# Final layer norm tail: more rows normalised wholly on the vector engine, with reordered statistics and matching Pool waits

A Trainium2 kernel in raw Bass, reviewed for correctness before it was run.

## The reference

~~~python
import jax
import jax.numpy as jnp
from jax import lax
import numpy as np
D_MODEL = 1024
BATCH = 1
SEQ = 1024
DEPTH = 2
GRID_W = 64
CTX_LEN = 256
RET_HEADS = 8
RET_DK = 64
RET_DV = 64
QK_WIDTH = RET_HEADS * RET_DK
RET_WIDTH = RET_HEADS * RET_DV
CONV_CH = 512
CONV_WIDTH = 31
MIX_WIDTH = RET_WIDTH + CONV_CH
D_FF = 4 * D_MODEL
CHUNK = 128
ROPE_BASE = 10000.0
LN_EPS = 1e-5
DEEPNORM_ALPHA = (2 * DEPTH) ** 0.25
DEEPNORM_BETA = (8 * DEPTH) ** -0.25
Q_OFF = 0
K_OFF = Q_OFF + QK_WIDTH
V_OFF = K_OFF + QK_WIDTH
G_OFF = V_OFF + RET_WIDTH
A_OFF = G_OFF + RET_WIDTH
B_OFF = A_OFF + CONV_CH
IN_WIDTH = B_OFF + CONV_CH
kernel_name = 'hybrid_retention_conformer_dit'
def layer_norm(x, w, b):
    xf = x.astype(jnp.float32)
    mu = jnp.mean(xf, axis=-1, keepdims=True)
    var = jnp.mean(jnp.square(xf - mu), axis=-1, keepdims=True)
    y = (xf - mu) * lax.rsqrt(var + LN_EPS)
    return (y * w.astype(jnp.float32) + b.astype(jnp.float32)).astype(x.dtype)
def modulate(h, shift, scale):
    return h * (1.0 + scale) + shift
def adaln(cond, w_ada, b_ada):
    return jnp.split(jax.nn.silu(cond) @ w_ada + b_ada, 6, axis=-1)
def rope_tables(n):
    rows = n // GRID_W
    row = jnp.repeat(jnp.arange(rows, dtype=jnp.float32), GRID_W)
    col = jnp.tile(jnp.arange(GRID_W, dtype=jnp.float32), rows)
    n_freq = RET_DK // 4
    inv = ROPE_BASE ** (-jnp.arange(n_freq, dtype=jnp.float32) / n_freq)
    ang = jnp.concatenate([row[:, None] * inv, col[:, None] * inv], axis=-1)
    return jnp.cos(ang), jnp.sin(ang)
def apply_rope(t, cos, sin):
    c = cos.astype(t.dtype)
    s = sin.astype(t.dtype)
    t1 = t[..., 0::2]
    t2 = t[..., 1::2]
    return jnp.stack([t1 * c - t2 * s, t1 * s + t2 * c], axis=-1).reshape(t.shape)
def split_heads(t, d):
    b, n, _ = t.shape
    return t.reshape(b, n, RET_HEADS, d).transpose(0, 2, 1, 3)
def flip_seq(t):
    return t[:, :, ::-1]
def retention_scan(q, k, v, log_gamma, s0):
    b, h, n, _ = q.shape
    dv = v.shape[-1]
    nc = n // CHUNK
    lg = log_gamma.astype(jnp.float32)[:, None]
    idx = jnp.arange(CHUNK, dtype=jnp.float32)
    diff = idx[:, None] - idx[None, :]
    intra = jnp.where(diff >= 0, jnp.exp(lg[:, :, None] * jnp.maximum(diff, 0.0)), 0.0)
    q_dec = jnp.exp(lg * (idx + 1.0))
    k_dec = jnp.exp(lg * (CHUNK - 1.0 - idx))
    c_dec = jnp.exp(lg * CHUNK)
    def chunks(t):
        return t.astype(jnp.float32).reshape(b, h, nc, CHUNK, t.shape[-1]).transpose(2, 0, 1, 3, 4)
    def step(s, qkv):
        qc, kc, vc = qkv
        scores = jnp.einsum('bhid,bhjd->bhij', qc, kc) * intra
        o = (jnp.einsum('bhij,bhjv->bhiv', scores, vc)
             + jnp.einsum('bhid,bhdv->bhiv', qc * q_dec[..., None], s))
        s = s * c_dec[..., None] + jnp.einsum('bhjd,bhjv->bhdv', kc * k_dec[..., None], vc)
        return s, o
    s_fin, o = lax.scan(step, s0.astype(jnp.float32), (chunks(q), chunks(k), chunks(v)))
    return o.transpose(1, 2, 0, 3, 4).reshape(b, h, n, dv), s_fin
def final_state(k, v, log_gamma):
    length = k.shape[2]
    lg = log_gamma.astype(jnp.float32)[:, None]
    w = jnp.exp(lg * (length - 1.0 - jnp.arange(length, dtype=jnp.float32)))
    return jnp.einsum('bhjd,bhjv->bhdv', k.astype(jnp.float32) * w[..., None], v.astype(jnp.float32))
def retention_readout(o, g, gn_w, gn_b):
    mu = jnp.mean(o, axis=-1, keepdims=True)
    var = jnp.mean(jnp.square(o - mu), axis=-1, keepdims=True)
    on = (o - mu) * lax.rsqrt(var + LN_EPS)
    b, h, n, dv = on.shape
    on = on.transpose(0, 2, 1, 3).reshape(b, n, h * dv)
    on = (on * gn_w.astype(jnp.float32) + gn_b.astype(jnp.float32)).astype(g.dtype)
    return jax.nn.silu(g) * on
def conformer_conv(a, gate, conv_w, conv_b, ln_w, ln_b):
    u = a * jax.nn.sigmoid(gate)
    u = lax.conv_general_dilated(
        u, conv_w[:, None, :], window_strides=(1,),
        padding=[(CONV_WIDTH // 2, CONV_WIDTH // 2)],
        dimension_numbers=('NWC', 'WIO', 'NWC'),
        feature_group_count=CONV_CH) + conv_b
    return jax.nn.silu(layer_norm(u, ln_w, ln_b))
def mixer_output(o_ret, p, gn_w, gn_b, conv_w, conv_b, cln_w, cln_b, w_out):
    ret = retention_readout(o_ret, p[..., G_OFF:A_OFF], gn_w, gn_b)
    conv = conformer_conv(p[..., A_OFF:B_OFF], p[..., B_OFF:IN_WIDTH], conv_w, conv_b, cln_w, cln_b)
    return jnp.concatenate([ret, conv], axis=-1) @ w_out
def mlp_sublayer(h, shift, scale, gate, w1, w2, ln_w, ln_b):
    y = jnp.square(jax.nn.relu(modulate(h, shift, scale) @ w1)) @ w2
    return layer_norm(DEEPNORM_ALPHA * h + gate * y, ln_w, ln_b)
def setup_inputs(seed: int = 0) -> dict:
    key = jax.random.key(seed)
    ks = jax.random.split(key, 22)
    f32 = jnp.float32
    def nrm(k, shape, s):
        return jax.random.normal(k, shape, f32) * s
    base_rate = jnp.log(-jnp.log1p(-(2.0 ** (-5.0 - jnp.arange(RET_HEADS, dtype=f32)))))
    v_scale = jnp.ones((IN_WIDTH,), f32).at[V_OFF:G_OFF].set(DEEPNORM_BETA)
    return {
        'x': nrm(ks[0], (BATCH, SEQ, D_MODEL), 1.0),
        'c': nrm(ks[1], (BATCH, D_MODEL), 1.0),
        'ctx': nrm(ks[2], (BATCH, CTX_LEN, D_MODEL), 1.0),
        'c_ctx': nrm(ks[3], (D_MODEL,), 1.0),
        'w_ada': nrm(ks[4], (DEPTH, D_MODEL, 6 * D_MODEL), 0.5 * D_MODEL ** -0.5),
        'b_ada': nrm(ks[5], (DEPTH, 6 * D_MODEL), 0.01),
        'w_in': nrm(ks[6], (DEPTH, D_MODEL, IN_WIDTH), D_MODEL ** -0.5) * v_scale,
        'ret_log_rate_fwd': base_rate + nrm(ks[7], (DEPTH, RET_HEADS), 0.1),
        'ret_log_rate_bwd': base_rate + nrm(ks[8], (DEPTH, RET_HEADS), 0.1),
        'ret_gn_w': 1.0 + nrm(ks[9], (DEPTH, RET_WIDTH), 0.02),
        'ret_gn_b': nrm(ks[10], (DEPTH, RET_WIDTH), 0.02),
        'conv_w': nrm(ks[11], (DEPTH, CONV_WIDTH, CONV_CH), CONV_WIDTH ** -0.5),
        'conv_b': nrm(ks[12], (DEPTH, CONV_CH), 0.02),
        'conv_ln_w': 1.0 + nrm(ks[13], (DEPTH, CONV_CH), 0.02),
        'conv_ln_b': nrm(ks[14], (DEPTH, CONV_CH), 0.02),
        'w_out': nrm(ks[15], (DEPTH, MIX_WIDTH, D_MODEL), DEEPNORM_BETA * MIX_WIDTH ** -0.5),
        'ln1_w': 1.0 + nrm(ks[16], (DEPTH, D_MODEL), 0.02),
        'ln1_b': nrm(ks[17], (DEPTH, D_MODEL), 0.02),
        'w_ff1': nrm(ks[18], (DEPTH, D_MODEL, D_FF), D_MODEL ** -0.5),
        'w_ff2': nrm(ks[19], (DEPTH, D_FF, D_MODEL), DEEPNORM_BETA * D_FF ** -0.5),
        'ln2_w': 1.0 + nrm(ks[20], (DEPTH, D_MODEL), 0.02),
        'ln2_b': nrm(ks[21], (DEPTH, D_MODEL), 0.02),
    }
def reference(x, c, ctx, c_ctx, w_ada, b_ada, w_in, ret_log_rate_fwd, ret_log_rate_bwd,
              ret_gn_w, ret_gn_b, conv_w, conv_b, conv_ln_w, conv_ln_b, w_out,
              ln1_w, ln1_b, w_ff1, w_ff2, ln2_w, ln2_b):
    n = x.shape[1]
    cos, sin = rope_tables(n)
    zero_state = jnp.zeros((x.shape[0], RET_HEADS, RET_DK, RET_DV), jnp.float32)
    for l in range(DEPTH):
        last = l == DEPTH - 1
        sh1, sc1, g1, sh2, sc2, g2 = [t[:, None, :] for t in adaln(c, w_ada[l], b_ada[l])]
        csh1, csc1, cg1, csh2, csc2, cg2 = adaln(c_ctx, w_ada[l], b_ada[l])
        lg_f = -jnp.exp(ret_log_rate_fwd[l])
        lg_b = -jnp.exp(ret_log_rate_bwd[l])
        hc = modulate(ctx, csh1, csc1)
        if last:
            pkv = hc @ w_in[l][:, K_OFF:G_OFF]
            kc = split_heads(pkv[..., :QK_WIDTH], RET_DK)
            vc = split_heads(pkv[..., QK_WIDTH:], RET_DV)
            s_f = final_state(kc, vc, lg_f)
            s_b = final_state(flip_seq(kc), flip_seq(vc), lg_b)
        else:
            pc = hc @ w_in[l]
            qc = split_heads(pc[..., Q_OFF:K_OFF], RET_DK)
            kc = split_heads(pc[..., K_OFF:V_OFF], RET_DK) * (RET_DK ** -0.5)
            vc = split_heads(pc[..., V_OFF:G_OFF], RET_DV)
            oc_f, s_f = retention_scan(qc, kc, vc, lg_f, zero_state)
            oc_b, s_b = retention_scan(flip_seq(qc), flip_seq(kc), flip_seq(vc), lg_b, zero_state)
            mix_c = mixer_output(oc_f + flip_seq(oc_b), pc, ret_gn_w[l], ret_gn_b[l],
                                 conv_w[l], conv_b[l], conv_ln_w[l], conv_ln_b[l], w_out[l])
        p = modulate(x, sh1, sc1) @ w_in[l]
        q = apply_rope(split_heads(p[..., Q_OFF:K_OFF], RET_DK), cos, sin)
        k = apply_rope(split_heads(p[..., K_OFF:V_OFF], RET_DK), cos, sin) * (RET_DK ** -0.5)
        v = split_heads(p[..., V_OFF:G_OFF], RET_DV)
        o_f, _ = retention_scan(q, k, v, lg_f, s_f)
        o_b, _ = retention_scan(flip_seq(q), flip_seq(k), flip_seq(v), lg_b, s_b)
        mix_x = mixer_output(o_f + flip_seq(o_b), p, ret_gn_w[l], ret_gn_b[l],
                             conv_w[l], conv_b[l], conv_ln_w[l], conv_ln_b[l], w_out[l])
        x = layer_norm(DEEPNORM_ALPHA * x + g1 * mix_x, ln1_w[l], ln1_b[l])
        x = mlp_sublayer(x, sh2, sc2, g2, w_ff1[l], w_ff2[l], ln2_w[l], ln2_b[l])
        if not last:
            ctx = layer_norm(DEEPNORM_ALPHA * ctx + cg1 * mix_c, ln1_w[l], ln1_b[l])
            ctx = mlp_sublayer(ctx, csh2, csc2, cg2, w_ff1[l], w_ff2[l], ln2_w[l], ln2_b[l])
    return x
_drawn_inputs = setup_inputs
def setup_inputs(seed=0):
    import zlib
    import numpy as np
    out = dict(_drawn_inputs(seed))
    spreads = {}
    factors = {'b_ada': 6.312,
     'ret_log_rate_fwd': 22.648,
     'ret_log_rate_bwd': 22.712,
     'ret_gn_w': 41.925,
     'ret_gn_b': 41.938,
     'conv_b': 8.0,
     'conv_ln_w': 34.129,
     'conv_ln_b': 34.402}
    for name, (base, spread) in spreads.items():
        noise = np.random.default_rng([zlib.crc32(name.encode()), seed]).standard_normal(out[name].shape)
        drawn = base * np.exp(spread * noise) if base else spread * noise
        out[name] = jnp.asarray(drawn.astype(out[name].dtype))
    for name, factor in factors.items():
        out[name] = (out[name] * factor).astype(out[name].dtype)
    return out
~~~

## The kernel before

This version passed the check below.

Parts that the change does not touch are left out, as marked.

~~~python
from contextlib import ExitStack
import numpy as np
import concourse.bass as bass
from concourse import mybir
from concourse.alu_op_type import AluOpType as ALU
F32 = mybir.dt.float32
F32R = mybir.dt.float32r
ACT = mybir.ActivationFunctionType
AX = mybir.AxisListType
P = 128
D = 1024
KT = D // P
DEPTH = 2
CTX_TILES, LAT_TILES = 2, 8
NT = CTX_TILES + LAT_TILES
NTOK = NT * P
HEADS, DK = 8, 64
PAIRS = HEADS // 2
CONV = 512
TAPS = 31
REACH = TAPS // 2
FF = 4 * D
IN_WIDTH = 6 * 512
GRID_W = 64
EPS = 1e-5
ALPHA = float((2 * DEPTH) ** 0.25)
K_SCALE = DK ** -0.5
UNIT = 1024
BLK = 256
NBLK = FF // BLK
RING = 6
IN_UNITS, OUT_UNITS = 24, 8
LAYER_UNITS = IN_UNITS + OUT_UNITS + 4 * NBLK
UT = REACH + CTX_TILES * P + 2 * REACH + LAT_TILES * P + REACH
def tiles_of(layer):
    return list(range(0 if layer < DEPTH - 1 else CTX_TILES, NT))
def chunks_of(layer):
    lat = [(CTX_TILES, 4), (CTX_TILES + 4, 4)]
    return ([(0, CTX_TILES)] if layer < DEPTH - 1 else []) + lat
def run_order(layer, i):
    runs = list(range(len(chunks_of(layer))))
    return runs[1:] + runs[:1] if layer == 0 and i else runs
GROUPS = [("AB", 0), ("AB", 1), ("Q", 0), ("AB", 2), ("Q", 1), ("AB", 3), ("Q", 2), ("Q", 3)]
IN_HALVES = (3,)
UNIT_OF = {group: sum(2 if kind == "AB" else 4 for kind, _ in GROUPS[:i]) for i, group in enumerate(GROUPS)}
PROJ_BANKS = 3
DEEP = 4
ADA_FIRST = 2
ADA_OWN = list(range(ADA_FIRST, 6))
ADA_PIECES_FIRST = ADA_FIRST * KT
ADA_PIECES_OWN = len(ADA_OWN) * KT
def conv_chain(layer):
    lat = len(chunks_of(layer)) - 2
    return [(tap, r) for r in (*range(lat, lat + 2), *range(lat)) for tap in range(TAPS)]
def high_by_scalar(layer, which, j):
    if which == 0:
        return layer == 1 and (j < 4 or j % 2 == 1)
    return j % 2 == 1
def high_by_vector(layer, which, steps):
    return sum(not high_by_scalar(layer, which, j) for j in range(steps))
def whole_by_vector(layer, ln, j):
    return ln == "ln2" and j >= len(tiles_of(layer)) - (2 if layer == DEPTH - 1 else 1)
def last_kind(group):
    return "G" if group[1] in IN_HALVES else "Q"
F_ORDER = list(range(NT))
B_ORDER = [*range(CTX_TILES - 1, -1, -1), *range(NT - 1, CTX_TILES - 1, -1)]
def tile_order(p):
    return B_ORDER if p % 2 else F_ORDER
def item_order(layer, p):
    return [t for t in tile_order(p + 1) if t in tiles_of(layer)]
def mix_in_plan(layer):
    tiles = tiles_of(layer)
    runs = len(chunks_of(layer))
    steps = []
    for kind, i in GROUPS:
        if kind == "AB":
            steps += [(half, i, r) for r in run_order(layer, i) for half in "BA"]
        elif i in IN_HALVES:
            steps += [("K", i, t) for t in tile_order(i)] + [("G", i, t) for t in item_order(layer, i)]
        else:
            steps += [(kind, i, t) for t in tile_order(i)]
    def last_step(u):
        group = max((g for g in GROUPS if UNIT_OF[g] <= u), key=UNIT_OF.get)
        kind = last_kind(group) if group[0] == "Q" else "BA"[u - UNIT_OF[group]]
        return max(n for n, st in enumerate(steps) if st[:2] == (kind, group[1]))
    loads = [(u, 0 if u < RING else last_step(u - RING)) for u in range(4, IN_UNITS + 4)]
    chain = conv_chain(layer)
    group_end = {last_step(UNIT_OF[g] + (1 if g[0] == "AB" else 3)) for g in GROUPS}
    plan, evacs, posts, ready = [], list(range(len(steps))), [i for i, st in enumerate(steps) if st[0] in "QKG"], []
    scored, valued, evac_at, taps = set(), set(), {}, []
    keyed, asked, scans = set(), set(), [[(p, k) for p in range(PAIRS) for k in range(1, NT)] for _ in range(2)]
    items = [(p, t) for p in range(PAIRS) for t in item_order(layer, p)]
    n = 0
    pieces = [(s, k) for s in (() if layer else ADA_OWN) for k in range(KT)]
    finished, stored, pause, consumed, fetches = [], [], 3, False, [5]
    def load_units(count):
        for u, _ in loads[:count]:
            plan.append(("load", u))
            if u < IN_UNITS + 3:
                fetches.append(u + 2)
        del loads[:count]
    def freed_early(u, since, n):
        in_pair = u >= RING and any(g[0] == "Q" and 0 <= u - RING - UNIT_OF[g] < 3 for g in GROUPS)
        return since < n or (since == n and in_pair)
    while n < len(steps) or posts or len(valued) < PAIRS * len(tiles) or pieces or finished or stored:
# ... lines 106 to 128 left out
        else:
            late = n > len(steps) + 1
            following = [x for x in ready if x not in scored][:1]
            for x in following:
                plan.append(("scores", *x, late))
# ... lines 134 to 137 left out
        while evacs and evacs[0] <= n:
            kind, p, t = steps[evacs[0]]
            if kind in "QK" and p and t in tiles and (p - 1, t) not in valued:
                break
            if kind == "A":
# ... lines 143 to 159 left out
        for d, order in enumerate((F_ORDER, B_ORDER)):
            while scans[d]:
                p, j = scans[d][0]
                if (p, order[j - 1]) not in keyed or p and order[j] in tiles and (p - 1, order[j]) not in valued:
                    break
                plan.append(("scan", p, d, j))
# ... lines 166 to 200 left out
        n += 1
    assert not taps and not loads
    return steps, plan
def step_counts(layer, steps):
    tiles = tiles_of(layer)
    def before(counted):
        return [sum(counted(*st) for st in steps[:i]) for i in range(len(steps) + 1)]
    return {
        "B": before(lambda kind, i, t: kind == "B"),
# ... lines 210 to 230 left out
def layer_counts(l):
    n = len(tiles_of(l))
    runs = len(chunks_of(l))
    conv_steps, q_tiles, ret_steps = 4 * runs, PAIRS * NT, PAIRS * n
    roped, turned = q_tiles + len(IN_HALVES) * n, ret_steps + len(IN_HALVES) * n
    t_in, t_mlp = (1 + runs if l else runs) * KT, runs * KT
    hidden, shares = 2 * runs * NBLK, 2 * n * NBLK
    each = {
        1: "kdec_done mask_arg mask_exp zero_set",
        2: "dec_op one_added",
        n: "scaled cvt_done cnorm cn_var cn_pow conv_aff gn_cent gn_var gn_pow gn_norm mix_a mixtr_done "
           "cn_shift mix_hi mix_lo silu_g sq_done ln_var ln_pow ln_shift ln_act ln1_done ln2_var ln2_pow",
        n // 2: "ln_x ln_own",
    }
    counts = {name: k for k, names in each.items() for name in names.split()}
    counts.update(
# ... lines 247 to 251 left out
        z_done=2 * n, z_read=2 * n)
    whole = sum(whole_by_vector(l, "ln2", j) for j in range(n))
    for name in "ln2_shift ln2_act ln2_done".split():
        counts[name] = n - whole
    counts["ln2_whole"] = whole
    for name, odd in (("ln2_own", 0), ("ln2_x", 1)):
        counts[name] = sum(j % 2 == odd and not whole_by_vector(l, "ln2", j) for j in range(n))
    for name in "v_ready vdec_done u_evac".split():
        counts[name] = q_tiles
    for name in "evac_q qd_done sd_done score_done prob_done val_done comb_a comb_b comb_done".split():
        counts[name] = ret_steps
    for name in "h_done relu_done h_sq h_high h_split".split():
        counts[name] = hidden
    for name in "y_done y_gated y_read".split():
        counts[name] = shares
    pairs = {"g_st": 8 * ret_steps, "o_st": 8 * ret_steps}
    pairs["res_in"] = 8 * n
    return counts, pairs
def build(nc, x, c, ctx, c_ctx, w_ada, b_ada, w_in, rate_f, rate_b, gn_w, gn_b, conv_w, conv_b,
          cln_w, cln_b, w_out, ln1_w, ln1_b, w_ff1, w_ff2, ln2_w, ln2_b, const_cols, const_rope, out):
    es = ExitStack()
    with es:
        es.enter_context(nc.allow_non_contiguous_dma(reason="small per-channel columns"))
        def sb(name, shape, dt=F32):
            return es.enter_context(nc.sbuf_tensor(name, shape, dt))
        def sem(name):
            return es.enter_context(nc.semaphore(name))
        ada_d = nc.dram_tensor("ada_rows", (DEPTH, 2, 6 * D), F32, kind="Internal").ap()
        o_d = nc.dram_tensor("retention_rows", (DEPTH, NTOK, 512), F32, kind="Internal").ap()
        g_d = nc.dram_tensor("gate_rows", (DEPTH, NTOK, 512), F32, kind="Internal").ap()
        cv_d = nc.dram_tensor("conv_columns", (DEPTH, 4, P, NTOK), F32, kind="Internal").ap()
        x_d = nc.dram_tensor("residual_rows", (LAT_TILES * P, D), F32, kind="Internal").ap()
        X_WORDS, W_WORDS, H_WORDS, SLOTS = 2 * KT * NTOK, 4 * UNIT, 2 * NTOK, 2 * UNIT
        with nc.sbuf_tensor("plain_words", [P, X_WORDS + 2 * W_WORDS + 2 * H_WORDS], F32) as plain:
# ... lines 286 to 293 left out
        KEEP, Y_SIZE = 664, 6400
        WORK = KEEP + NT * D + Y_SIZE
# ... lines 296 to 329 left out
        XA = KEEP
        YA = XA + NT * D
        X = work[:, XA:YA].rearrange("p (t d) -> p t d", d=D)
# ... lines 333 to 367 left out
        H_AT = X_WORDS + 2 * W_WORDS
        ada_half = [plain[:, at + SLOTS:at + H_WORDS] for at in (H_AT, H_AT + H_WORDS)]
        ada_b = [work[:, WORK - 2 * P:WORK], plain[:, ADA_PIECES_FIRST * D:ADA_PIECES_FIRST * D + 2 * P]]
        banks = [es.enter_context(nc.psum_tensor(f"bank{i}", [P, 512], F32)) for i in range(8)]
# ... lines 372 to 389 left out
        S = {name: sem(name) for name in counts}
# ... lines 391 to 402 left out
        BEFORE = [counted_before(l) for l in range(DEPTH)]
        PLANS = [mix_in_plan(l) for l in range(DEPTH)]
        COUNTS = [step_counts(l, PLANS[l][0]) for l in range(DEPTH)]
# ... lines 406 to 449 left out
        def unit_released(eng, l, u):
# ... lines 451 to 459 left out
            else:
# ... lines 461 to 463 left out
                else:
                    eng.wait_ge(S["z_done"], s0["z_done"] + (g + 1) * len(tiles_of(l)))
        def slot_free(eng, l, u):
            n_in = IN_UNITS + OUT_UNITS
            if u < RING:
                if l and u < 2:
                    eng.wait_ge(S["h_done"], BEFORE[l]["h_done"])
                elif l:
                    eng.wait_ge(S["y_done"], BEFORE[l - 1]["y_done"] + 2 * len(tiles_of(l - 1)) * NBLK)
            elif u < n_in:
                unit_released(eng, l, u - RING)
# ... lines 475 to 539 left out
        def last_block(l):
# ... lines 541 to 546 left out
            return seq
        def by_vector(ln, j):
            return j % 2 == 1
        def beside_ln1(l):
# ... lines 551 to 583 left out
        def norm2_ready(eng, l, j):
# ... lines 585 to 587 left out
            if j + 1 > before:
                eng.wait_ge(S["ln2_whole"], s0["ln2_whole"] + j + 1 - before)
        def ln_source_ready(eng, l, which, t_last):
            if which:
                eng.wait_ge(S["ln1_done"], BEFORE[l]["ln1_done"] + tiles_of(l).index(t_last) + 1)
            elif l:
                norm2_ready(eng, l - 1, tiles_of(l - 1).index(t_last))
# ... lines 595 to 610 left out
        def _(sp):
# ... lines 612 to 650 left out
            for l in range(DEPTH):
# ... lines 652 to 683 left out
                R = len(conv_ranges(l))
# ... lines 685 to 802 left out
        def _(pe):
# ... lines 804 to 813 left out
            def transpose_step(l, which, j):
# ... lines 815 to 819 left out
                if l and which == 0 and 0 < j < nb:
                    pe.wait_ge(S["y_read"], s0["y_read"] - 2 * len(tiles_of(l - 1)) + shares_read(l - 1, tr_bank(0, j)))
                if j >= nb:
                    pe.wait_ge(S["split_in"], s0["split_in"] + base + j - nb + 1)
# ... lines 824 to 826 left out
            for l in range(DEPTH):
# ... lines 828 to 973 left out
                HB, YB = 2 * len(chunks), 2 * n
                u0 = l * LAYER_UNITS + IN_UNITS + OUT_UNITS
                def hidden(b, ci, first, halves=(0, 1), groups=range(KT)):
                    t0, nt = chunks[ci]
                    for f in halves:
# ... lines 979 to 992 left out
                        if groups[-1] == KT - 1:
                            mm.then_inc(S["h_done"], 1)
                def share(b, first, pieces=None, tiles=range(n)):
                    for ti in tiles:
                        t = T[ti]
                        if pieces and ti == n // 2:
                            ada_visit(*pieces)
                        for half in range(2):
# ... lines 1001 to 1006 left out
                            if yi >= share_reuse(l, yi) or not first:
                                pe.wait_ge(S["y_read"], s0["y_read"] + b * YB + (yi - share_reuse(l, yi) + 1))
                            for f in range(2):
                                wc = slice(half * 512, (half + 1) * 512)
# ... lines 1011 to 1040 left out
                for kind, i in last_block(l):
                    if kind == "hidden":
                        hidden(NBLK - 1, i // 2, False, [i % 2])
                    else:
                        share(NBLK - 1, False, None, [i])
        @block.scalar
        def _(act):
            fetch(act, 0, unit_parts(0, 0))
            act.wait_ge(cond_in, 32)
            nc.scalar.activation(cond_s, cond, ACT.Silu).then_inc(cond_ready, 1)
            def normalise(l, ln, j):
                t = tiles_of(l)[j]
                act.wait_ge(S[ln + "_shift"], BEFORE[l][ln + "_shift"] + j + 1)
                nc.scalar.activation(X[:, t, :], X[:, t, :], ACT.Identity, bias=shift[:, j % 2, :], scale=rs[:, j % 2, :]).then_inc(S[ln + "_act"], 1)
            def load(l, u):
                split_high(act, l, u, next_unit(l, u))
# ... lines 1057 to 1072 left out
            for l in range(DEPTH):
                s0, T = BEFORE[l], tiles_of(l)
                n = len(T)
                if l == 0:
# ... lines 1077 to 1090 left out
                R = len(conv_ranges(l))
                for a in plan:
# ... lines 1093 to 1117 left out
                    elif a[0] == "evac":
# ... lines 1119 to 1129 left out
                        else:
                            rope_at, kv_at, g = (counted[name][i] for name in ("rope", "kv", "gate"))
                            if rope_at >= 2:
                                act.wait_ge(S["rot_done"], s0["rot_done"] + 2 * (rope_at - 1))
                            own = slice(P if kind == "K" or not has_query(l, t) else 0, P if kind == "G" else 2 * P)
                            nc.scalar.activation(qk_raw[:, rope_at % 2, own], ps[:, own], ACT.Copy).then_inc(S["qk_ready"], 1)
                            if kind != "G":
# ... lines 1137 to 1222 left out
                for turn, steps_now in enumerate(beside_ln1(l)):
                    if 1 <= turn <= n:
                        normalise(l, "ln", turn - 1)
                    for i in steps_now:
                        modulate_step(l, 1, i)
                chunks = chunks_of(l)
                HB, YB = 2 * len(chunks), 2 * n
                u0 = l * LAYER_UNITS + IN_UNITS + OUT_UNITS
                def hidden(b, j, first=False):
                    nt = chunks[j // 2][1]
                    act.wait_ge(S["h_done"], s0["h_done"] + b * HB + (j + 1))
                    if j >= 2 or not first:
                        act.wait_ge(S["h_split"], s0["h_split"] + b * HB + (j - 1))
                    nc.scalar.activation(relu[:, j % 2, 0:nt * P], banks[j % 2][:, 0:nt * P], ACT.Relu).then_inc(S["relu_done"], 1)
                def next_weights(b, next_fetches):
                    for sl, following in enumerate(next_fetches):
                        if sl == 2:
                            act.wait_ge(S["y_done"], s0["y_done"] + b * YB + YB)
                        un = u0 + 4 + sl
                        if l and sl >= 2:
# ... lines 1243 to 1245 left out
                        nc.scalar.activation(slot(mlp_slot(l, sl), 0), raw[:, un % 2, :], ACT.Copy).then_inc(w_high, 1)
                        if following is not None:
                            act.wait_ge(w_ready, b * 4 + un)
                            fetch(act, (un + 1) % 2, following)
# ... lines 1250 to 1252 left out
                for kind, *at in first_block(l):
                    if kind == "turn":
                        modulate_step(l, 1, at[0])
                    elif at[2] == KT - 1:
                        ci, f = at[:2]
                        hidden(0, 2 * ci + f, True)
                        if ci == len(chunks) - 2 and f:
                            split_high(act, l, IN_UNITS + OUT_UNITS + 2, None)
                        if ci == len(chunks) - 1 and not f:
                            load(l, IN_UNITS + OUT_UNITS + 3)
                        if ci >= len(chunks) - 2 and f:
# ... lines 1264 to 1267 left out
                next_weights(0, [*rest_of(1), mlp_unit_parts(l, 2, 0)])
                with act.Fori(1, NBLK - 2) as b:
                    for j in range(HB):
                        hidden(b, j)
                    next_weights(b, [*rest_of(b + 1), mlp_unit_parts(l, b + 2, 0)])
                more = l + 1 < DEPTH
                for j in range(HB):
                    hidden(NBLK - 2, j)
                next_weights(NBLK - 2, [*rest_of(NBLK - 1), unit_parts(l + 1, 0) if more else None])
                seq = last_block(l)
                for p in range(len(seq) + 1):
                    if p < len(seq) and seq[p][0] == "hidden":
                        hidden(NBLK - 1, seq[p][1])
                    if p and seq[p - 1][0] == "share" and not whole_by_vector(l, "ln2", seq[p - 1][1]):
                        normalise(l, "ln2", seq[p - 1][1])
                    if more and len(seq) - p < 3:
                        if len(seq) - p == 2:
# ... lines 1285 to 1290 left out
        def _(pool):
# ... lines 1292 to 1295 left out
            for l in range(DEPTH):
                s0, T = BEFORE[l], tiles_of(l)
                n = len(T)
                for u in range(2 if l else 0, 4):
# ... lines 1300 to 1306 left out
                for a in plan:
                    if a[0] == "load":
                        split_low(pool, l, a[1])
                    elif a[0] == "evac" and steps[a[1]][0] in "QKG":
# ... lines 1311 to 1320 left out
                        tmp = rot_tmp.rearrange("p (h f e) -> p h f e", h=4, e=2)
                        heads = slice(2 if kind == "K" or not has_query(l, t) else 0, 2 if kind == "G" else 4)
                        src, dst, tmp = (piece[:, heads] for piece in (src, dst, tmp))
                        half = [P, heads.stop - heads.start, DK // 2]
# ... lines 1325 to 1331 left out
                        pool.wait_ge(S["rot_part"], s0["rot_part"] + 4 * (q + 1))
                        nc.gpsimd.tensor_tensor(dst[:, :, :, 0], dst[:, :, :, 0], tmp[:, :, :, 0], ALU.subtract).then_inc(S["rot_done"], 1)
                        nc.gpsimd.tensor_tensor(dst[:, :, :, 1], dst[:, :, :, 1], tmp[:, :, :, 1], ALU.add).then_inc(S["rot_done"], 1)
                        if kind == "G":
                            continue
                        pool.wait_ge(S["v_ready"], s0["v_ready"] + kv_at + 1)
                        if kv_at:
                            before = max(i for i in range(a[1]) if steps[i][0] in "QK")
                            pool.wait_ge(S["post_done"], s0["post_done"] + counted["rope"][before] + 1)
                        kd = k_dec_raw if (l == DEPTH - 1 and t < CTX_TILES) else k_dec
                        by_head = [P, 2, 2, DK]
                        nc.gpsimd.tensor_tensor(v_dec.rearrange("p (h d e) -> p h d e", h=2, d=2),
                                                v_sb[:, t, :].rearrange("p (h e) -> p h e", h=2).unsqueeze(2).to_broadcast(by_head),
                                                kd[:, 2 * p:2 * p + 2, :].unsqueeze(3).to_broadcast(by_head), ALU.mult).then_inc(S["vdec_done"], 1)
                for st in range(n + 1):
                    j = st - 1
                    if j >= 0:
                        o = X[:, T[j], 0:512]
                        if j == 0:
                            pool.wait_ge(S["rows_in"], s0["rows_in"] + 32)
                        pool.wait_ge(S["gn_norm"], s0["gn_norm"] + j + 1)
                        nc.gpsimd.tensor_tensor(o, o, rows[:, 0, :], ALU.mult).then_inc(S["gn_aff"], 1)
                        pool.wait_ge(S["gn_aff"], s0["gn_aff"] + 2 * j + 1)
                        nc.gpsimd.tensor_tensor(o, o, rows[:, 1, :], ALU.add).then_inc(S["gn_aff"], 1)
                        pool.wait_ge(S["gn_aff"], s0["gn_aff"] + 2 * j + 2)
                        pool.wait_ge(S["silu_g"], s0["silu_g"] + j + 1)
                        nc.gpsimd.tensor_tensor(o, o, g_in[:, j % DEEP, :], ALU.mult).then_inc(S["mix_a"], 1)
                    if st < n:
                        pool.wait_ge(S["cn_var"], s0["cn_var"] + st + 1)
                        if st >= 2:
                            pool.wait_ge(S["cnorm"], s0["cnorm"] + st - 1)
                        nc.gpsimd.tensor_tensor(rs[:, st % 2, :], mv[:, st % 2, 1:2], neg_half[:, 0:1], ALU.pow).then_inc(S["cn_pow"], 1)
                        pool.wait_ge(S["gn_var"], s0["gn_var"] + st + 1)
                        nc.gpsimd.tensor_tensor(gstat[:, st % 2, 2 * HEADS:], gstat[:, st % 2, HEADS:2 * HEADS], neg_half[:, 0:HEADS], ALU.pow).then_inc(S["gn_pow"], 1)
                    if st in (4, 5):
                        split_low(pool, l, IN_UNITS + st)
                for u in range(6, 10):
                    split_low(pool, l, IN_UNITS + u)
                def layer_norm_part(ln, done, ln_rows):
                    for st in range(n + 2):
                        if st < n:
                            pool.wait_ge(S[ln + "_var"], s0[ln + "_var"] + st + 1)
                            if st >= 2:
                                pool.wait_ge(S[ln + "_act"], s0[ln + "_act"] + st - 1)
                            nc.gpsimd.tensor_tensor(rs[:, st % 2, :], mv[:, st % 2, 1:2], neg_half[:, 0:1], ALU.pow).then_inc(S[ln + "_pow"], 1)
                        if st >= 2 and not whole_by_vector(l, ln, st - 2):
                            j = st - 2
                            xt = X[:, T[j], :]
                            if by_vector(ln, j):
                                pool.wait_ge(S[ln + "_x"], s0[ln + "_x"] + sum(by_vector(ln, i) for i in range(j + 1)))
                            else:
                                pool.wait_ge(S[ln + "_act"], s0[ln + "_act"] + j + 1)
                                nc.gpsimd.tensor_tensor(xt, xt, ln_rows[:, 0, :], ALU.mult).then_inc(S[ln + "_own"], 1)
                                pool.wait_ge(S[ln + "_own"], s0[ln + "_own"] + j // 2 + 1)
                            nc.gpsimd.tensor_tensor(xt, xt, ln_rows[:, 1, :], ALU.add).then_inc(done, 1)
                        if ln == "ln" and l and st in (1, 4):
                            gate_weights(0, u0 + 2 + (st > 1))
                        if ln == "ln2" and l + 1 < DEPTH and st in (5, 7):
                            split_low(pool, l + 1, (st - 5) // 2)
                u0 = l * LAYER_UNITS + IN_UNITS + OUT_UNITS
                def gate_weights(b, un):
                    pool.wait_ge(raw_in[un % 2], b * 64 + 32 * (un // 2 + 1))
                    nc.gpsimd.tensor_tensor(raw[:, un % 2, :], raw[:, un % 2, :], gate2[:, 0, :], ALU.mult).then_inc(w_gated, 1)
                pool.wait_ge(S["gate_in"], s0["gate_in"] + 32)
                if l:
                    pool.wait_ge(S["gate2_in"], s0["gate2_in"] + 32)
                layer_norm_part("ln", S["ln1_done"], ln1_rows)
                for u in (2, 3):
                    split_low(pool, l, IN_UNITS + OUT_UNITS + u)
                def mlp_block(b, units):
                    for sl in range(units):
                        un = u0 + 4 + sl
                        if l and sl >= 2:
                            gate_weights(b, un)
                        pool.wait_ge(w_high, b * 4 + (un + 1))
                        nc.gpsimd.tensor_tensor(slot(mlp_slot(l, sl), 1), raw[:, un % 2, :], slot(mlp_slot(l, sl), 0).bitcast(F32), ALU.subtract).then_inc(w_ready, 1)
                with pool.Fori(0, NBLK - 1) as b:
                    mlp_block(b, 4)
                pool.wait_ge(S["ln2_in"], s0["ln2_in"] + 32)
                layer_norm_part("ln2", S["ln2_done"], ln2_rows)
        @block.vector
        def _(dve):
            chained = [0]
            def link(ins):
                chained[0] += 1
                ins.then_inc(dve_chain, 1)
                dve.wait_ge(dve_chain, chained[0])
# ... lines 1419 to 1427 left out
            def split_step(l, which, j):
# ... lines 1429 to 1432 left out
                dve.wait_ge(S["mod_in"], s0["mod_in"] + base + j + 1)
                if not high_by_scalar(l, which, j):
                    nc.vector.tensor_copy(x_hi[:, k, cols], m32).then_inc(S["hi_in"], 1)
                    dve.wait_ge(S["hi_in"], s0["hi_in"] + (high_by_vector(l, 0, N_IN0) if which else 0) + high_by_vector(l, which, j + 1))
                nc.vector.tensor_tensor(x_lo[:, k, cols], m32, x_hi[:, k, cols].bitcast(F32), ALU.subtract).then_inc(S["split_in"], 1)
            def row_stats(par, t, done):
                for half in range(2):
                    nc.vector.bn_stats(bn[:, par, 6 * half:6 * half + 6], X[:, t, half * 512:(half + 1) * 512]).then_inc(dve_chain, 1)
# ... lines 1441 to 1443 left out
                nc.vector.tensor_scalar(mv[:, par, 1:2], mv[:, par, 1:2], EPS, None, ALU.add).then_inc(done, 1)
            def ln_shift(l, j, ln):
                dve.wait_ge(S[ln + "_pow"], BEFORE[l][ln + "_pow"] + j + 1)
                nc.vector.tensor_scalar(shift[:, j % 2, :], mv[:, j % 2, 0:1], rs[:, j % 2, :], -1.0, ALU.mult, ALU.mult).then_inc(S[ln + "_shift"], 1)
            def whole_centre(l, j):
                xt = X[:, tiles_of(l)[j], :]
                link(nc.vector.scalar_tensor_tensor(xt, xt, mv[:, j % 2, 0:1], ln2_rows[:, 0, :], ALU.subtract, ALU.mult))
            def whole_scale(l, j):
                xt = X[:, tiles_of(l)[j], :]
                dve.wait_ge(S["ln2_pow"], BEFORE[l]["ln2_pow"] + j + 1)
                nc.vector.scalar_tensor_tensor(xt, xt, rs[:, j % 2, :], ln2_rows[:, 1, :], ALU.mult, ALU.add).then_inc(S["ln2_whole"], 1)
            def ln_weight(l, j, ln, ln_rows):
                if by_vector(ln, j):
                    dve.wait_ge(S[ln + "_act"], BEFORE[l][ln + "_act"] + j + 1)
                    xt = X[:, tiles_of(l)[j], :]
                    nc.vector.tensor_tensor(xt, xt, ln_rows[:, 0, :], ALU.mult).then_inc(S[ln + "_x"], 1)
            for l in range(DEPTH):
                s0, T = BEFORE[l], tiles_of(l)
                n = len(T)
                for s in range(0 if l else ADA_FIRST):
# ... lines 1464 to 1482 left out
                R = len(runs)
# ... lines 1484 to 1626 left out
                for st, steps_now in enumerate(beside_ln1(l)):
# ... lines 1628 to 1632 left out
                    if 1 <= st <= n:
                        ln_shift(l, st - 1, "ln")
                    if st < n:
                        dve.wait_ge(S["z_read"], s0["z_read"] + n + st + 1)
                        row_stats(st % 2, T[st], S["ln_var"])
                    if st == 2:
                        dve.wait_ge(S["gate_in"], s0["gate_in"] + 32)
                    if st >= 2:
                        ln_weight(l, st - 2, "ln", ln1_rows)
                    for i in steps_now:
                        split_step(l, 1, i)
                chunks = chunks_of(l)
                HB, YB = 2 * len(chunks), 2 * n
                def hidden(b, j, first):
# ... lines 1647 to 1652 left out
                    dve.wait_ge(S["h_sq"], s0["h_sq"] + b * HB + (j + 1))
                    if j == 0 and not first:
                        dve.wait_ge(S["y_done"], s0["y_done"] + b * YB)
                    nc.vector.tensor_copy(h_hi[:, j % 2, cols], a32).then_inc(S["h_high"], 1)
                    dve.wait_ge(S["h_high"], s0["h_high"] + b * HB + (j + 1))
                    nc.vector.tensor_tensor(h_lo[:, j % 2, cols], a32, h_hi[:, j % 2, cols].bitcast(F32), ALU.subtract).then_inc(S["h_split"], 1)
                def share(b, first, tiles=range(n)):
                    for ti in tiles:
                        t = T[ti]
                        if first:
                            if ti == 0:
                                dve.wait_ge(S["gate2_in"], s0["gate2_in"] + 32)
                            dve.wait_ge(S["scaled"], s0["scaled"] + ti + 1)
                        for half in range(2):
                            yi = 2 * ti + half
                            hc = slice(half * 512, (half + 1) * 512)
                            dve.wait_ge(S["y_done"], s0["y_done"] + b * YB + (yi + 1))
                            gated = share_bank(l, yi)[:, :]
                            if not l:
                                nc.vector.tensor_tensor(gated, gated, gate2[:, cond_of(t), hc], ALU.mult).then_inc(S["y_gated"], 1)
                                dve.wait_ge(S["y_gated"], s0["y_gated"] + b * YB + (yi + 1))
                            nc.vector.tensor_tensor(X[:, t, hc], X[:, t, hc], gated, ALU.add).then_inc(S["y_read"], 1)
                for kind, *at in first_block(l):
                    if kind == "turn":
                        split_step(l, 1, at[0])
                    elif at[2] == KT - 1:
                        hidden(0, 2 * at[0] + at[1], True)
                share(0, True)
                if l == 0:
                    with dve.Fori(0, 6) as s:
                        for half in range(2):
                            b = s * 2 + (half + 1)
                            for j in range(HB):
                                hidden(b, j, False)
                            share(b, False)
                        dve.wait_ge(ada_used, s * KT + 7 * KT)
                        dve.wait_ge(bias_in, s * 64 + 64 * 7)
                        for q in range(4):
                            row = ada_bias_rows(ADA_FIRST, q)
                            last = nc.vector.tensor_tensor(row, ps_ada[32 * q:32 * q + 2, 0:2 * P], row, ALU.add)
                        last.then_inc(ada_row, 1)
                with dve.Fori(1 if l else 13, NBLK - 1) as b:
                    for j in range(HB):
                        hidden(b, j, False)
                    share(b, False)
                if l + 1 < DEPTH:
                    s1 = BEFORE[l + 1]
                    dve.wait_ge(S["small_in"], s1["small_in"] + 96)
                    nc.vector.tensor_scalar(modc[:, 1, :, :], modc[:, 1, :, :], 1.0, None, ALU.add).then_inc(S["one_added"], 1)
                dve.wait_ge(S["ln2_in"], s0["ln2_in"] + 32)
                seq = last_block(l)
                for p in range(len(seq) + 2):
                    if p < len(seq) and seq[p][0] == "hidden":
                        hidden(NBLK - 1, seq[p][1], False)
                    elif p < len(seq):
                        ti = seq[p][1]
                        share(NBLK - 1, False, [ti])
                    if 0 < p <= len(seq) and seq[p - 1][0] == "share":
                        if whole_by_vector(l, "ln2", seq[p - 1][1]):
                            dve.wait_ge(S["ln2_var"], s0["ln2_var"] + seq[p - 1][1] + 1)
                            whole_centre(l, seq[p - 1][1])
                        else:
                            ln_shift(l, seq[p - 1][1], "ln2")
                    if p < len(seq) and seq[p][0] == "share":
                        dve.wait_ge(S["y_read"], s0["y_read"] + (NBLK - 1) * YB + 2 * (ti + 1))
                        row_stats(ti % 2, T[ti], S["ln2_var"])
                    if p > 1 and seq[p - 2][0] == "share":
                        if whole_by_vector(l, "ln2", seq[p - 2][1]):
                            whole_scale(l, seq[p - 2][1])
                        else:
                            ln_weight(l, seq[p - 2][1], "ln2", ln2_rows)
                    if l + 1 < DEPTH and p >= len(seq) - 1:
                        for j in ((0, 1), (2, 3), (4, 5, 6, 7))[p - len(seq) + 1]:
                            split_step(l + 1, 0, j)
INPUTS = ["x", "c", "ctx", "c_ctx", "w_ada", "b_ada", "w_in", "ret_log_rate_fwd", "ret_log_rate_bwd",
          "ret_gn_w", "ret_gn_b", "conv_w", "conv_b", "conv_ln_w", "conv_ln_b", "w_out", "ln1_w", "ln1_b",
          "w_ff1", "w_ff2", "ln2_w", "ln2_b"]
def kernel(**inputs):
    import concourse.bacc as bacc
    from concourse.bass_utils import run_bass_kernel_spmd
    nc = bacc.Bacc("TRN2", target_bir_lowering=False, num_devices=1)
    arrays = {name: np.ascontiguousarray(inputs[name]) for name in INPUTS}
    arrays.update(shape_constants())
    args = [nc.dram_tensor(f"in_{name}", a.shape, mybir.dt.from_np(a.dtype), kind="ExternalInput").ap() for name, a in arrays.items()]
    out = nc.dram_tensor("out", (1, LAT_TILES * P, D), F32, kind="ExternalOutput").ap()
    build(nc, *args, out)
    result = run_bass_kernel_spmd(nc, [{f"in_{name}": a for name, a in arrays.items()}], core_ids=[0])
    return result.results[0]["out"]
~~~

## The change

In the last layer, the second layer norm of the final four tiles is to run entirely on the vector engine as two fused passes, instead of only the final two. This shortens the Scalar and Pool chain at the end of the kernel. Pool's reuse of the two `rs` slots now waits on `ln2_whole` when the previous user of the slot was a whole tile, since such tiles no longer raise `ln2_act`. Row statistics of the current tile are issued before the previous tile is centred, so that Pool's power step can start earlier and overlap.

~~~diff
--- before.py
+++ after.py
@@ -58,9 +58,9 @@
     return j % 2 == 1
 def high_by_vector(layer, which, steps):
     return sum(not high_by_scalar(layer, which, j) for j in range(steps))
 def whole_by_vector(layer, ln, j):
-    return ln == "ln2" and j >= len(tiles_of(layer)) - (2 if layer == DEPTH - 1 else 1)
+    return ln == "ln2" and j >= len(tiles_of(layer)) - (4 if layer == DEPTH - 1 else 1)
 def last_kind(group):
     return "G" if group[1] in IN_HALVES else "Q"
 F_ORDER = list(range(NT))
 B_ORDER = [*range(CTX_TILES - 1, -1, -1), *range(NT - 1, CTX_TILES - 1, -1)]
@@ -1370,10 +1370,12 @@
                 def layer_norm_part(ln, done, ln_rows):
                     for st in range(n + 2):
                         if st < n:
                             pool.wait_ge(S[ln + "_var"], s0[ln + "_var"] + st + 1)
-                            if st >= 2:
+                            if st >= 2 and not whole_by_vector(l, ln, st - 2):
                                 pool.wait_ge(S[ln + "_act"], s0[ln + "_act"] + st - 1)
+                            elif st >= 2:
+                                pool.wait_ge(S["ln2_whole"], s0["ln2_whole"] + sum(whole_by_vector(l, ln, i) for i in range(st - 1)))
                             nc.gpsimd.tensor_tensor(rs[:, st % 2, :], mv[:, st % 2, 1:2], neg_half[:, 0:1], ALU.pow).then_inc(S[ln + "_pow"], 1)
                         if st >= 2 and not whole_by_vector(l, ln, st - 2):
                             j = st - 2
                             xt = X[:, T[j], :]
@@ -1706,17 +1708,17 @@
                         hidden(NBLK - 1, seq[p][1], False)
                     elif p < len(seq):
                         ti = seq[p][1]
                         share(NBLK - 1, False, [ti])
+                    if p < len(seq) and seq[p][0] == "share":
+                        dve.wait_ge(S["y_read"], s0["y_read"] + (NBLK - 1) * YB + 2 * (ti + 1))
+                        row_stats(ti % 2, T[ti], S["ln2_var"])
                     if 0 < p <= len(seq) and seq[p - 1][0] == "share":
                         if whole_by_vector(l, "ln2", seq[p - 1][1]):
                             dve.wait_ge(S["ln2_var"], s0["ln2_var"] + seq[p - 1][1] + 1)
                             whole_centre(l, seq[p - 1][1])
                         else:
                             ln_shift(l, seq[p - 1][1], "ln2")
-                    if p < len(seq) and seq[p][0] == "share":
-                        dve.wait_ge(S["y_read"], s0["y_read"] + (NBLK - 1) * YB + 2 * (ti + 1))
-                        row_stats(ti % 2, T[ti], S["ln2_var"])
                     if p > 1 and seq[p - 2][0] == "share":
                         if whole_by_vector(l, "ln2", seq[p - 2][1]):
                             whole_scale(l, seq[p - 2][1])
                         else:
~~~

## The check

The check is the build for the chip, then a run in the instruction-level simulator with its race detector on. The run must end, and the outputs must be finite and agree with the reference within bounds. The ways it can end:

A. it passes
B. a data race: two accesses to the same memory (SBUF, PSUM or DRAM) that nothing orders, a PSUM bank conflict among them
C. a semaphore race: a wait that different increments can meet, or an increment or clear that is not ordered with a wait and can change what the wait sees
D. deadlock or hang: instructions wait on each other for ever, whether the build finds the cycle, the simulator stops, or the run times out
E. NaN or inf turns up in an output or on the way
F. wrong values: finite, but they differ from the reference by more than the check allows
G. a read of memory that was never written or still holds another tile's data, or an access out of bounds
H. the build refuses the kernel: no space, an operand or instruction that the hardware rules do not allow, or a check of the builder such as low-precision accumulation
I. the chip stops the program with an error

## The review, before the run

**Which tiles change.** In layer 1, n = 8, so `whole_by_vector` now holds for j = 4..7; it held for 6 and 7. In layer 0 it still holds for j = 9 only. The shares of tiles 4..7 need both hidden halves of the second chunk. They should therefore be the last four, consecutive entries of `seq`.

**`rs` (2 slots; Pool writes, Scalar or DVE reads).** pow(4) and pow(5) wait `ln2_act` >= 3 and >= 4, which normalise(2) and normalise(3) supply. pow(6) waits `ln2_whole` >= 1 and pow(7) waits >= 2, raised by whole_scale(4) and whole_scale(5). Without this branch pow(6) would wait for a fifth `ln2_act`, and only four exist. The new branch is right. In layer 0 st - 2 is at most 7 there, so nothing changes.

**Deadlock.** whole_scale(4) runs in the trip of share(6) and needs only pow(4). pow(6) needs row_stats(6) and whole_scale(4), both in that trip. whole_scale(6) comes two trips later. There is no cycle.

**Counts.** `layer_counts` derives `ln2_shift`, `ln2_act` and `ln2_done` = 4, `ln2_whole` = 4, `ln2_own` = 2 and `ln2_x` = 2 from the same predicate. Scalar's normalise and Pool's affine part test it too. `norm2_ready` appears to be generic.

**`shift`, `bn`, X.** ln_shift(j) waits pow(j), which waited for normalise(j-2). `bn` belongs to DVE alone and is chained. whole_centre is linked before whole_scale on the same X tile.

**`mv` (2 slots; DVE writes, Pool and DVE read).** This place deserves the least trust. Pool reads the variance in `tensor_tensor(rs[:, st % 2, :], mv[:, st % 2, 1:2], ...)`. Two tiles later `row_stats(ti % 2, ...)` overwrites the same slot.

For an ordinary tile the write-after-read order comes from `ln_shift`. It waits `ln2_pow` >= j+1 one trip after row_stats(j), hence before row_stats(j+2).

A whole tile has no such wait. `whole_centre` waits only for `ln2_var`, which is DVE's own semaphore. The first wait for pow(j) is in `whole_scale(j)`, and that stands after row_stats(j+2) in the same trip.

Taking tile 4, DVE's order is:
- Trip of share 4: row_stats(4), then ln_shift(3), which waits pow(3).
- Trip of share 5: share(5), row_stats(5), whole_centre(4), then ln_weight(3), which waits `ln2_act` >= 4.
- Trip of share 6: share(6), row_stats(6) writing `mv[:, 0]`, whole_centre(5), and only then whole_scale(4), which waits `ln2_pow` >= 5.

Nothing before row_stats(6) waits for pow(4). A transitive path was sought:
- `y_done` comes from PE, whose weights for the last block were ready before Pool entered this part.
- `ln2_act` comes from Scalar, which waits on `ln2_shift`, satisfied by pow(3).
- `y_read` is DVE's own.
- Pool's `ln2_done` should serve only the output stores.

The left-out lines of `row_stats` have room for little more than the chain wait and the aggregation; that function receives no layer or norm name from which to form a pow wait.

So pow(4)'s read of `mv[:, 0, 1:2]` and row_stats(6)'s write are unordered. The same holds for pow(5) and row_stats(7) on slot 1. Before the change the whole tiles were the last one or two, so no row_stats(j+2) followed them.

Moving the statistics ahead of centring does not create this hazard, since the old order also put row_stats before whole_scale. It does not close it either.

**Values.** By timing, Pool probably finishes pow(4) long before share(6), so numbers would likely be right. A detector that follows semaphore order should still report the pair. The numerics are the same fused form that passed for tiles 6 and 7.

A 0.12, B 0.80, C 0.02, D 0.03, E 0.005, F 0.015, G 0.005, H 0.003, I 0.002.

Forecast: B.

## The result

The version failed with a data race.

~~~text
RaceCondition: Single-core race (core 0)
WRITE(work) without proper synchronization with prior op READ(work) which is Pool instruction #1069, but this WRITE is only synchronized with Pool instructions through #1067.
Prior Instruction I-14867 :  PL TensorTensor wait:S[ln2_act]>=12 out=[dt.float32@work_set+448:[[17304, 128], [1, 1]]] in=[dt.float32@work_set+445:[[17304, 128], [1, 1]], dt.float32@work_set+132:[[17304, 128], [1, 1]]] op=AluOpType.pow  update:S[ln2_pow]++1
Current Instruction I-19903 : DVE BNStatsAggregate wait:S[dve_chain]>=234 out=[dt.float32@work_set+444:[[17304, 128], [1, 2]]] in=[dt.float32@work_set+420:[[17304, 128], [1, 12]]]  update:S[dve_chain]++1
~~~

## The repair

A later version passed the same check. Against the failing version:

~~~diff
--- before.py
+++ after.py
@@ -1705,18 +1705,20 @@
                 seq = last_block(l)
                 for p in range(len(seq) + 2):
                     if p < len(seq) and seq[p][0] == "hidden":
                         hidden(NBLK - 1, seq[p][1], False)
                     elif p < len(seq):
                         ti = seq[p][1]
                         share(NBLK - 1, False, [ti])
                     if p < len(seq) and seq[p][0] == "share":
                         dve.wait_ge(S["y_read"], s0["y_read"] + (NBLK - 1) * YB + 2 * (ti + 1))
+                        if ti >= 2 and whole_by_vector(l, "ln2", ti - 2):
+                            dve.wait_ge(S["ln2_pow"], s0["ln2_pow"] + ti - 1)
                         row_stats(ti % 2, T[ti], S["ln2_var"])
                     if 0 < p <= len(seq) and seq[p - 1][0] == "share":
                         if whole_by_vector(l, "ln2", seq[p - 1][1]):
                             dve.wait_ge(S["ln2_var"], s0["ln2_var"] + seq[p - 1][1] + 1)
                             whole_centre(l, seq[p - 1][1])
                         else:
                             ln_shift(l, seq[p - 1][1], "ln2")
                     if p > 1 and seq[p - 2][0] == "share":
                         if whole_by_vector(l, "ln2", seq[p - 2][1]):
~~~

## Why

**The fault.** In layer 1, `n` is 8, and the changed predicate makes tiles 4 to 7 whole tiles. `mv` has two slots, picked by `ti % 2`. Tile 6 therefore writes its statistics where tile 4's were. Pool reads the variance of tile 4 from that slot:

`nc.gpsimd.tensor_tensor(rs[:, st % 2, :], mv[:, st % 2, 1:2], neg_half[:, 0:1], ALU.pow)`

For an ordinary tile, `ln_shift` protected this read. It waits on `ln2_pow` one trip after `row_stats`, so the DVE had seen Pool's read before it reached the slot again. A whole tile calls `whole_centre` instead, which of the two statistics needs only the mean; the waits around it, on `ln2_var` and `dve_chain`, are for the DVE's own increments. The first wait on tile 4's pow is in `whole_scale(4)`. That call stands after `row_stats(6)` in the same trip.

**Matching the message.**
- Layer 0 raises `ln2_act` 10 - 1 = 9 times. The Pool wait is `s0 + st - 1`, so `wait:S[ln2_act]>=12` gives st = 4 in layer 1, the pow of tile 4.
- It reads `work_set+445`. The `BNStatsAggregate` writes two words from `work_set+444`, the mean and variance of the same slot.
- Tile 4's own statistics are ordered before the pow by `ln2_var`. The only later even tile is 6, so the write is `row_stats(6)`.
- The DVE's latest link to Pool is the pow of tile 3. It comes directly through `ln_shift(3)`. `ln_weight(3)` adds nothing, because its `ln2_act` traces back through Scalar to `ln_shift(3)`.
- After the pow of tile 3, Pool adds into tile 1 and then runs the pow of tile 4. If only these tensor operations are numbered, they are #1067, #1068 and #1069. The numbering rule is not shown.

Tile 5 and `row_stats(7)` have the same gap on slot 1. The text printed names the slot 0 pair alone.

**The repair.** Two lines are added before `row_stats`: the test `if ti >= 2 and whole_by_vector(l, "ln2", ti - 2):` and the wait `dve.wait_ge(S["ln2_pow"], s0["ln2_pow"] + ti - 1)`. Layer 0 raises `ln2_pow` 10 times, so the waits are for 15 at tile 6 and 16 at tile 7. These are the increments attached to the pows of tiles 4 and 5, the Pool reads of the two slots that `row_stats(6)` and `row_stats(7)` overwrite.

This is a cure and not a silencing. The overwrite is held until the reading instruction has completed. It adds no cycle: the pows of tiles 4 and 5 need statistics already issued and `normalise(2)` and `normalise(3)`, whose shifts the DVE issued in earlier trips; the add into tile 1, ahead of them in Pool's order, needs `ln_weight(1)`, which is earlier too. In layer 0 the test never holds, since only tile 9 is whole.

**Lines that are not the cause.** The new Pool wait on `ln2_whole` guards the two `rs` slots, and the repair keeps it. Without it the pow of tile 6 would wait for `ln2_act` 14, while only 9 + 4 = 13 increments exist.

Moving `row_stats` ahead of centring is kept too. In the older order it also stood before `whole_scale`, so going from two whole tiles to four should race there as well (not run).

**Not settled.** The body of `last_block` and part of `row_stats` are left out. No run shows the failing version's output values. The report calls the Pool read the prior operation, so in that run the read seems to have come first.

## On a chip

It could do harm: if Pool lags, tile 6's statistics replace tile 4's variance before Pool reads it, and tile 4 is scaled wrongly, with nothing in this code to report it. This rests on the code, where Pool's row-wide work for tiles 0 and 1 precedes that pow, and on the Trainium skill page "Trainium Architecture — The Big Picture", which says engines run independently and unsynchronised access to the same memory is a real hazard. How often the timing would allow it on a chip is not shown.

## The review in hindsight

The review was right in letter, buffer, tile pair and instruction pair. The deciding step was to ask what had ordered `mv` reuse for an ordinary tile, and then whether the replacement path kept it: "A whole tile has no such wait." It then listed the DVE's order trip by trip and placed `row_stats(6)` before `whole_scale(4)`.

Its search for a transitive path also holds. The tool's text says the write was synchronised with Pool only through an earlier instruction, which agrees with the finding that `ln2_act` leads back only to the pow of tile 3.

It kept the `rs` question apart from the `mv` question. The new `ln2_whole` wait could have given the impression that all two-slot reuse was covered. It also judged correctly that the reordering neither makes nor closes the gap; the repair leaves that order in place. No real flaw is visible.

## What to carry to other kernels

When items move from one code path to another, list every wait on the old path and every buffer it protected, including buffers it protected only by the way. Here the wait inside `ln_shift` also licensed the reuse of `mv`. When more items take a path, check whether some of them now have a successor on the same rotating slot; with two slots, a path safe for the last two tiles is not thereby safe for four. Check, slot array by slot array, that each overwrite is ordered after every reader of the slot, on every engine that reads it.
